# A change to a kernel

A Trainium2 kernel in Tile. Each change is traced through the code before it is run; then its result is given, and at the end why.

## The inputs

From the reference program:

~~~python
D_MODEL = 1024
BATCH = 1
SEQ = 128
DEPTH = 2
DEC_BATCH = 1
DEC_SEQ = 512
PAST_LEN = 128
GRID_W = 64
F_GROUPS = 4
F_GROUP_W = 128
F_W = F_GROUPS * F_GROUP_W
CONV_W = 512
CONV_K = 31
N_HEADS = 8
QK_NOPE = 64
QK_ROPE = 32
V_DIM = 64
QK_DIM = QK_NOPE + QK_ROPE
Q_LORA = 384
KV_LORA = 256
ROPE_BASE = 10000.0
Q_BLOCK = 128
N_BRANCH = 3
IN_COLS = F_W + 2 * CONV_W + Q_LORA + KV_LORA + QK_ROPE
D_FF = 2816
FFN_K = 3
EPS = 1e-6
kernel_name = 'hybrid_fourier_conformer_mla_prefix_dit'
~~~

The reference program's inputs, by name, type and shape:

~~~text
x_prompt: float32 [1, 128, 1024]
x_sample: float32 [1, 512, 1024]
cache_ckv: float32 [1, 2, 128, 256]
cache_krope: float32 [1, 2, 128, 32]
c: float32 [1, 1024]
c_ctx: float32 [1024]
ada_w: float32 [2, 1024, 6144]
ada_b: float32 [2, 6144]
norm1_g: float32 [2, 1024]
norm2_g: float32 [2, 1024]
w_in: float32 [2, 1024, 2208]
w_gate: float32 [2, 1024, 3072]
b_gate: float32 [2, 3072]
w_fourier: float32 [2, 512, 1024]
conv_dw: float32 [2, 31, 512]
conv_dw_b: float32 [2, 512]
conv_ln_g: float32 [2, 512]
conv_ln_b: float32 [2, 512]
w_conv_out: float32 [2, 512, 1024]
q_norm_g: float32 [2, 384]
w_q_up: float32 [2, 384, 768]
kv_norm_g: float32 [2, 256]
w_kv_up: float32 [2, 256, 1024]
qk_q_g: float32 [2, 96]
qk_k_g: float32 [2, 96]
w_mla_out: float32 [2, 512, 1024]
w_out: float32 [2, 1024, 1024]
ffn_up: float32 [2, 1024, 5632]
ffn_dw: float32 [2, 3, 5632]
ffn_dw_b: float32 [2, 5632]
ffn_down: float32 [2, 2816, 1024]
~~~

## The kernel

This version passes the check below. Parts that the changes do not touch are left out, as marked.

~~~python
import math
from contextlib import ExitStack, contextmanager
from itertools import chain
import numpy as np
import concourse.bass as bass
import concourse.tile as tile
from concourse import mybir
from concourse.masks import make_identity
F32 = mybir.dt.float32
F32R = mybir.dt.float32r
AF = mybir.ActivationFunctionType
ALU = mybir.AluOpType
AX = mybir.AxisListType
DEPTH = 2
D = 1024
NT = 640
# ... lines 17 to 19 left out
KT = 8
# ... lines 21 to 26 left out
UPW = 686
UCW = 656
# ... lines 29 to 100 left out
    for i, (key, width, split) in enumerate(plan):
# ... lines 102 to 108 left out
class Stream:
# ... lines 110 to 134 left out
            t = self.pool.tile([128, LOAD], F32, tag="raw", name=f"raw{self.next_load}", bufs=3)
# ... lines 136 to 141 left out
    def _ready_to(self, i):
        nc = self.nc
        while self.next_ready <= i and self.next_ready < len(self.plan):
# ... lines 145 to 147 left out
            key, w, split = self.plan[j]
            raw = self.loaded[gi]
            if split:
                hi = self.pool.tile([128, CH], F32R, tag="whi", name=f"whi{j}")
# ... lines 152 to 160 left out
    def get(self, *key):
        assert self.plan[self.pos][0] == key, (self.plan[self.pos][0], key)
        i = self.pos
        self.pos += 1
        self._ready_to(i)
        last = i
        while last + 1 < len(self.plan) and last < i + self.look and self.plan[last + 1][2]:
            last += 1
        self._ready_to(last)
        return self.ready.pop(i)
class Kern:
    def __init__(self, tc, ctx, A, O):
        self.tc, self.nc, self.ctx, self.A, self.O = tc, tc.nc, ctx, A, O
        nc = self.nc
        E = ctx.enter_context
        self.cst = E(tc.tile_pool(name="cst", bufs=1))
        self.lay = E(tc.tile_pool(name="lay", bufs=1))
        self.stg = E(tc.tile_pool(name="stg", bufs=4))
        self.hp = E(tc.tile_pool(name="hp", bufs=16))
        self.xp = E(tc.tile_pool(name="xp", bufs=8))
        self.ps = None
        self.dram = E(tc.tile_pool(name="dram", bufs=1, space=bass.MemoryType.DRAM))
        self.n = 0
        self.st = Stream(tc, self.stg, A["ws"], 2)
    def nm(self, s):
        self.n += 1
        return f"{s}_{self.n}"
    def psum(self):
        return self.ps.tile([128, 1024], F32, tag="ps", name=self.nm("ps"), bufs=self.nbig)
# ... lines 190 to 195 stand in the diff
            self.ps, self.nbig = p, nbig
            yield
        self.ps, self.nbig = old
    def rpool(self, name, bufs=1):
        return self.tc.tile_pool(name=self.nm(name), bufs=bufs, side="right", reuse_waits="tile")
    def lpool(self, name, bufs=1):
        return self.tc.tile_pool(name=self.nm(name), bufs=bufs, side="left", reuse_waits="tile")
    def xt(self, w=NT, dt=F32, name="x"):
        return self.xp.tile([128, NT], dt, tag="x", name=self.nm(name))
    @staticmethod
    def v2(p, n=320):
        return p.rearrange("p (a b) -> p a b", a=2)[:, :, :n]
    @staticmethod
    def halves(t):
        return t.rearrange("p (a b) -> p a b", a=2)
    def setup(self):
        nc, c, A = self.nc, self.cst, self.A
        self.x = []
        cc = c.tile([128, 8, 2], F32, name="cc")
        nc.sync.dma_start(out=cc, in_=A["cc"])
        for k in range(KT):
            t = self.xt()
            nc.sync.dma_start(out=t, in_=A["xT"][:, k, :])
            self.x.append(t)
        self.ident = c.tile([128, 128], F32, name="ident")
# ... lines 221 to 229 left out
        self.rope = c.tile([128, 4, 64], F32, name="rope")
        nc.sync.dma_start(out=self.rope, in_=A["rope"])
        th = c.tile([128, 8, 2], F32, name="cth")
        nc.scalar.activation(th, cc, AF.Tanh, scale=0.5)
        nc.vector.scalar_tensor_tensor(th, th, 1.0, cc, op0=ALU.add, op1=ALU.mult)
# ... lines 235 to 241 left out
        for _ in self.ada_gen(l, g):
            pass
    def ada_gen(self, l, g):
# ... lines 245 to 262 left out
        src = q[:, 0:512].rearrange("p (b j v) -> p j b v", b=4, j=4)[:, :, :, 0:2]
        dst = self.mods[l][:, g * 16 : (g + 1) * 16, :].rearrange("p (j b) v -> p j b v", j=4)
        ab = self.par(l, "ada_b")[:, g * 16 : (g + 1) * 16]
        abv = ab.rearrange("p (j b) -> p j b", j=4).unsqueeze(3).to_broadcast([128, 4, 4, 2])
        nc.vector.tensor_tensor(dst, src, abv, op=ALU.add)
# ... lines 268 to 278 left out
    def rstd_big(self, tmp, p, n, w=320, tables=False):
# ... lines 280 to 283 left out
        pv = self.v2(p, w)
        yv, tv = self.halves(y), self.halves(t)
        self.after(nc.scalar.activation(yv, pv, AF.Ln, scale=1.0 / n, bias=self.eps[:, 0:1]), pre)
        nc.scalar.activation(yv, yv, AF.Exp, scale=-0.5)
# ... lines 288 to 291 left out
    def rstd_small(self, pool, ss, n, shape, tag):
        nc = self.nc
        y = pool.tile(shape, F32, tag=tag + "y", name=self.nm(tag + "y"))
        t = pool.tile(shape, F32, tag=tag + "t", name=self.nm(tag + "t"))
        nc.scalar.activation(y, ss, AF.Ln, scale=1.0 / n, bias=self.eps[:, 0:1])
        nc.scalar.activation(y, y, AF.Exp, scale=-0.5)
        nc.vector.scalar_tensor_tensor(t, y, -0.5 / n, y, op0=ALU.mult, op1=ALU.mult)
        nc.vector.scalar_tensor_tensor(t, ss, n * EPS, t, op0=ALU.add, op1=ALU.mult)
        nc.vector.scalar_tensor_tensor(y, t, 1.5, y, op0=ALU.add, op1=ALU.mult)
        return y
# ... lines 302 to 318 left out
    def htile(self, name, dt=F32R):
        return self.hp.tile([128, 644], dt, tag="h", name=self.nm(name))
    def norm(self, l, which, padded):
# ... lines 322 to 324 left out
        with self.rpool("nrm") as pool:
# ... lines 326 to 331 left out
            Am = self.lay.tile([128, 8, 2], F32, tag=f"A{which}", name=self.nm("A"))
# ... lines 333 to 335 left out
            hh = [self.htile("hh") for _ in range(KT)]
            hl = [self.htile("hl") for _ in range(KT)]
# ... lines 338 to 357 left out
            def apply(k, b):
                t = tmp("nt")
                for o, e, v in segs[b]:
                    d = 0 if not padded else (1 if v == 0 else 2)
                    B = md[:, base + k, v : v + 1]
# ... lines 363 to 384 left out
    def gemm(self, p, l, kind, m, xh, xl, n=8, M=128, outs=None, start=True, stop=True):
# ... lines 386 to 388 left out
        for h in range(n // half):
            wh, wl = self.st.get(kind, l, m, h)
# ... lines 391 to 396 left out
    def gemm_multi(self, l, items, xh, xl, order, outs=None):
        if outs is None:
            outs = lambda p: [(p[:, 0:320], 0, 320), (p[:, 512:832], 320, 640)]
        w = [[self.st.get(kind, l, m, h) for h in range(2)] for _, kind, m in items]
        def run(i, k, oo):
            wh, wl = w[i][k // 4]
            c = slice((k % 4) * 128, (k % 4 + 1) * 128)
            self.mm3(oo, wh[:, c], wl[:, c], xh[k], xl[k], k == 0, k == KT - 1)
        if order == "tok":
            for b in range(2):
                for k in range(KT):
                    for i, it in enumerate(items):
                        run(i, k, [outs(it[0])[b]])
        else:
            for h in range(2):
                for i, it in enumerate(items):
                    for k in range(4 * h, 4 * h + 4):
                        run(i, k, outs(it[0]))
    def split(self, hi, lo, src):
        self.nc.scalar.copy(hi, src)
        self.nc.vector.tensor_tensor(lo, src, hi.bitcast(F32), op=ALU.subtract)
    def layer(self, l):
        nc, tc, A, O = self.nc, self.tc, self.A, self.O
        last = l == DEPTH - 1
        if l == 0:
            with self.psums(3):
                self.ada_group(0, 0)
                h = self.norm(l, 1, False)
        else:
            h = self.hnext
        if l > 0:
            xd = self.dram.tile([128, KT, NT], F32, name=f"xd{l}")
            for k in range(KT):
                nc.sync.dma_start(out=xd[:, k, :], in_=self.x[k])
# ... lines 431 to 446 stand in the diff
        if not last:
            with self.psums(3):
                self.hnext = self.norm(l + 1, 1, False)
# ... lines 450 to 456 stand in the diff
            return self.xt(name=n)
        gq = self.lay.tile([128, 96], F32, tag="gq", name=self.nm("gq"))
        pgq, pgk = self.par(l, "gq"), self.par(l, "gk")
# ... lines 460 to 475 stand in the diff
                ca = pp.tile([128, 2, 128], F32, name=self.nm("ca"))
                nc.sync.dma_start(out=ca, in_=A["cckv"][:, l])
                nc.sync.dma_start(out=krt[:, 4, :], in_=A["ckr"][:, l])
                for k in range(2):
                    self.split(ckh[k][:, 512:640], ckl[k][:, 512:640], ca[:, k, :])
                raw = []
                acc = self.xt(name="sqa")
                pk = [self.psum() for _ in range(2)]
                self.gemm_multi(l, [(pk[0], "kv", 0), (pk[1], "kv", 1)], hh, hl, "tok")
                for m, p in enumerate(pk):
                    r = self.xt(name="kvraw")
                    nc.scalar.copy(self.halves(r), self.v2(p))
                    if m == 0:
                        nc.scalar.activation(self.halves(acc), self.v2(p), AF.Square)
                    else:
                        s = self.xt(name="sq")
                        nc.scalar.activation(self.halves(s), self.v2(p), AF.Square)
                        nc.vector.tensor_tensor(acc, acc, s, op=ALU.add)
                    raw.append(r)
                p = self.psum()
                self.colsum(p, acc)
                rs = self.rstd_big(xtmp, p, 256)
                g = self.par(l, "kvng")
                for k in range(2):
                    r = raw[k]
                    nc.vector.scalar_tensor_tensor(r, r, g[:, k : k + 1], rs, op0=ALU.mult, op1=ALU.mult)
# ... lines 502 to 509 stand in the diff
                    p = self.psum()
                    self.gemm(p, l, "ql", m, hh, hl)
                    r = self.xt(name="qraw")
                    nc.scalar.copy(self.halves(r), self.v2(p))
                    if m == 0:
                        nc.scalar.activation(self.halves(acc), self.v2(p), AF.Square)
                    else:
                        s = self.xt(name="sq")
                        nc.scalar.activation(self.halves(s), self.v2(p), AF.Square)
                        nc.vector.tensor_tensor(acc, acc, s, op=ALU.add)
                    raw.append(r)
                pkr = self.psum()
                self.gemm(pkr, l, "kr", 0, hh, hl, M=32)
                p = self.psum()
# ... lines 524 to 526 left out
                for k in range(3):
                    r = raw[k]
                    nc.vector.scalar_tensor_tensor(r, r, g[:, k : k + 1], rs, op0=ALU.mult, op1=ALU.mult)
                    self.split(qlh[k], qll[k], r)
                kr = pp.tile([32, NT], F32, name=self.nm("kr"))
                nc.scalar.copy(self.halves(kr), self.v2(pkr)[0:32])
                p2 = self.psum()
                for i in range(5):
                    nc.tensor.transpose(p2[:, i * 32 : (i + 1) * 32], kr[:, i * 128 : (i + 1) * 128], self.ident[0:32, 0:32])
                nc.scalar.copy(krt[:, 0:4, :], p2[:, 0:128].rearrange("p (i c) -> p i c", i=4))
                nc.scalar.copy(krt[:, 5, :], p2[:, 128:160])
                nc.sync.dma_start(out=O["kr"][:, l], in_=krt[:, 5, :])
                ksq = pp.tile([128, 6, 32], F32, name=self.nm("ksq"))
                nc.scalar.activation(ksq, krt, AF.Square)
                kss = pp.tile([128, 6], F32, name=self.nm("kss"))
                nc.vector.tensor_reduce(kss, ksq, axis=AX.X, op=ALU.add)
                kg = pp.tile([128, 6, 32], F32, name=self.nm("kg"))
                nc.vector.tensor_tensor(kg, krt, pgk[:, 64:96].unsqueeze(1).to_broadcast([128, 6, 32]), op=ALU.mult)
                r1 = pp.tile([128, 4, 32], F32, name=self.nm("r1"))
                nc.vector.tensor_tensor(r1[:, :, 0:16], kg[:, 0:4, 16:32], self.rope[:, :, 32:48], op=ALU.mult)
# ... lines 547 to 762 stand in the diff
        cb = self.par(l, "cdb")
        acc = []
        for m in range(4):
            a = mp.tile([128, UCW], F32, tag="cacc", name=self.nm("cacc"), bufs=4)
            for t in range(NTAP):
                ws = w[:, m * NTAP + t : m * NTAP + t + 1]
                if t == 0:
                    nc.vector.tensor_scalar(a, up[m][:, 0:UCW], ws, cb[:, m : m + 1], op0=ALU.mult, op1=ALU.add)
                else:
                    nc.vector.scalar_tensor_tensor(a, up[m][:, t : t + UCW], ws, a, op0=ALU.mult, op1=ALU.add)
# ... lines 773 to 779 stand in the diff
        nc.vector.tensor_tensor(s, s, acc[3], op=ALU.add)
        p = self.psum()
        self.colsum(p, s, UCW // 2)
        mu = tmp("cmu")
        nc.scalar.activation(self.halves(mu), self.v2(p, UCW // 2), AF.Copy, scale=1.0 / 512)
        yield
        for m in range(4):
            nc.vector.tensor_tensor(acc[m], acc[m], mu, op=ALU.subtract)
        sq = self.sumsq(tmp, acc)
        p = self.psum()
        self.colsum(p, sq, UCW // 2)
        rs = self.rstd_big(tmp, p, 512, UCW // 2, tables=True)
        yield
        gh = self.lay.tile([128, 8], F32, tag="gh", name=self.nm("gh"))
        o0 = PF["lng"][0]
        nc.vector.tensor_scalar(gh, self.pf[:, l, o0 : o0 + 8], 0.5, None, op0=ALU.mult)
        for m in range(4):
            z = acc[m]
            nc.vector.scalar_tensor_tensor(z, z, gh[:, m : m + 1], rs, op0=ALU.mult, op1=ALU.mult)
            th = tmp("cth")
            nc.scalar.activation(th, z, AF.Tanh, bias=gh[:, 4 + m : 5 + m])
            nc.scalar.activation(z, z, AF.Identity, bias=gh[:, 4 + m : 5 + m])
            nc.vector.scalar_tensor_tensor(z, th, 1.0, z, op0=ALU.add, op1=ALU.mult)
# ... lines 803 to 809 stand in the diff
        nc.vector.tensor_scalar(bgh, self.par(l, "bg"), 0.5, None, op0=ALU.mult)
        with self.rpool("mix") as mp, ExitStack() as ctx:
            def r640(tag, dt=F32, bufs=1):
                return mp.tile([128, NT], dt, tag=tag, name=self.nm(tag), bufs=bufs)
# ... lines 814 to 843 stand in the diff
                    self.gate(l, r640, "gf", "wf", m, hh, hl, yh, yl, bgh[:, m : m + 1], m1[m])
                    next(ad)
                    fill(9)
                next(ad)
                oh, ol = b640(4), b640(4)
                for k in range(4):
                    self.split(oh[k], ol[k], oT[k])
                x = []
                for k in range(KT):
                    t = self.xt()
                    nc.sync.dma_start(out=t, in_=xsrc[:, k, :])
                    x.append(t)
                self.x = x
                for m in range(8):
                    t = self.gate(l, r640, "ga", "wa", m, hh, hl, oh, ol, bgh[:, 16 + m : 17 + m], None)
                    nc.vector.tensor_tensor(m1[m], m1[m], t, op=ALU.add)
                    next(ad)
                    fill(7)
                next(ad)
# ... lines 863 to 868 stand in the diff
                        mh.append(mm.tile([128, NT], F32R, tag="mh", name=self.nm("mh"), bufs=8))
                        ml.append(mm.tile([128, NT], F32R, tag="ml", name=self.nm("ml"), bufs=8))
                        t = self.gate(l, r640, "gc", "wc", m, hh, hl, U[0], U[1], bgh[:, 8 + m : 9 + m], None)
                        nc.vector.tensor_tensor(m1[m], m1[m], t, op=ALU.add)
                        self.split(mh[m], ml[m], m1[m])
                    g1h = self.lay.tile([128, 8, 2], F32, tag="g1h", name=self.nm("g1h"))
                    nc.vector.tensor_scalar(g1h, self.mods[l][:, 16:24, :], 0.5, None, op0=ALU.mult)
                    for m in range(8):
                        p = self.psum()
                        self.gemm_multi(
                            l, [(p, "wo", m)], mh, ml, "tok" if m == 7 else "k",
# ... lines 880 to 882 left out
    def addx(self, m, p, g, segs):
        for pc, xc, n, v in segs:
            xs = self.x[m][:, xc : xc + n]
            self.nc.vector.scalar_tensor_tensor(
                xs, p[:, pc : pc + n], g[:, m, v : v + 1], xs, op0=ALU.mult, op1=ALU.add
            )
    def gate(self, l, r640, gk, wk, m, hh, hl, yh, yl, bias, out):
# ... lines 890 to 892 left out
        th = r640("gt", F32, 2)
        nc.scalar.activation(self.halves(th), self.v2(p), AF.Tanh, scale=0.5, bias=bias)
# ... lines 895 to 902 left out
    def fourier(self, l, fo, hh, hl, yh, yl, r640, fill):
# ... lines 904 to 918 left out
        for i in range(5):
# ... lines 920 to 931 left out
            else:
                tp = fo.tile([128, 520], F32, tag="tp", name=self.nm("tp"))
# ... lines 934 to 937 left out
        ps = [self.psum() for _ in range(2)]
        for hf in range(2):
            for kind in ("SC", "CS")[hf]:
                wh, wl = self.st.get(kind, l, 0, hf)
# ... lines 942 to 959 left out
        for pr in range(2):
            pq = self.psum()
            Cp, Sp = self.tb[:, 130:196], self.tb[:, 196:262]
            nc.tensor.matmul(pq[:, 0:66], lhsT=wcols(tp, pr, "P"), rhs=Cp, start=True, stop=True)
# ... lines 964 to 967 left out
            for src, o, L in ((ps[pr], 0, 512), (pq, 512, 128)):
                hw = L // 2 + 1
                pc = r640("gt", F32, 2)
# ... lines 971 to 979 left out
    def ffn(self, l, h2):
        nc = self.nc
        hh, hl = h2
        bg = self.ada_gen(l + 1, 0) if l + 1 < DEPTH else iter(())
# ... lines 984 to 986 left out
        with self.rpool("ffn") as fp:
            j0 = 0
            for part, n in enumerate(PARTS):
                act = []
                for j in range(j0, j0 + n):
                    tt = []
                    up = [self.psum(), self.psum()]
# ... lines 994 to 996 left out
                    for s, kind in enumerate(("upa", "upb")):
# ... lines 998 to 1004 left out
                        nc.scalar.activation(
                            self.halves(t), self.v2(p, 322), AF.Identity,
                            scale=w[:, 3 * jj + 1 : 3 * jj + 2], bias=fb[:, jj : jj + 1],
# ... lines 1008 to 1014 left out
                    th = fp.tile([128, 644], F32, tag="fh", name=self.nm("fh"), bufs=2)
# ... lines 1016 to 1019 left out
                    a = fp.tile([128, 644], F32R, tag="ah", name=self.nm("ah"), bufs=16)
                    b = fp.tile([128, 644], F32R, tag="al", name=self.nm("al"), bufs=16)
# ... lines 1022 to 1027 left out
                for m in range(8):
# ... lines 1029 to 1032 left out
                    for oo in ([[o] for o in outs] if tok else [outs]):
                        for k in range(n):
                            wh, wl = wd[k // 4]
# ... lines 1036 to 1054 left out
def tables():
# ... lines 1056 to 1071 left out
    C, S = cs(512, 258)
    C = C.reshape(4, 128, 258).transpose(1, 0, 2).astype(np.float32)
    S = S.reshape(4, 128, 258).transpose(1, 0, 2).astype(np.float32)
# ... lines 1075 to 1080 left out
    rope = np.concatenate([c, c, -s, s], axis=1)
    rope = rope.reshape(4, 128, 64).transpose(1, 0, 2)
    return tb, C, S, np.ascontiguousarray(rope)
def pack(inp):
    f = np.float32
    I = {k: np.asarray(v) for k, v in inp.items()}
# ... lines 1087 to 1089 left out
    tb, C, S, rope = tables()
# ... lines 1091 to 1122 left out
    def chunk(key):
# ... lines 1124 to 1134 left out
        if k in full:
            w, c0 = full[k]
# ... lines 1137 to 1185 left out
def kernel(**inputs):
# ... lines 1187 to 1190 left out
    A = {
        k: nc.dram_tensor(f"in_{k}", v.shape, mybir.dt.from_np(v.dtype), kind="ExternalInput").ap()
        for k, v in arrays.items()
    }
    O = {k: nc.dram_tensor(f"out_{k}", s, F32, kind="ExternalOutput").ap() for k, s in OUTS.items()}
# ... lines 1196 to 1199 left out
~~~

## The check

Each version is built for the chip and then run in the instruction-level simulator with its race detector on. The run must end, and the outputs must be finite and agree with the reference within bounds. A version can fail by a data race, a semaphore race, a deadlock, NaN or inf, wrong values, a read of memory that it has not written, or a refusal by the build. The simulator fills memory that was never written with NaN and refuses most reads of bytes that still belong to an earlier tile. Tile gives a tile its slot at its first write; tiles of one tag take their slots in the order in which the code first writes them, while other ready work may be reordered; a deadlock over slots is found when the kernel is built.

## Change 1, to the kernel above

~~~diff
--- before.py
+++ after.py
@@ -190,6 +190,17 @@
     def psum1(self):
         return self.ps.tile([128, 512], F32, tag="ps1", name=self.nm("ps1"), bufs=8 - 2 * self.nbig)
     @contextmanager
+    def psums_att(self):
+        old = (self.ps, self.nbig)
+        with self.tc.tile_pool(name=self.nm("psp"), bufs=1, space=bass.MemoryType.PSUM, reuse_waits="tile") as p:
+            self.ps, self.nbig = p, 3
+            yield
+        self.ps, self.nbig = old
+    def psum_s(self):
+        return self.ps.tile([128, 1024], F32, tag="pss", name=self.nm("pss"), bufs=2)
+    def psum_g(self):
+        return self.ps.tile([128, 1024], F32, tag="psg", name=self.nm("psg"), bufs=1)
+    @contextmanager
     def psums(self, nbig):
         old = (self.ps, getattr(self, "nbig", 0))
         with self.tc.tile_pool(name=self.nm("psp"), bufs=1, space=bass.MemoryType.PSUM, reuse_waits="tile") as p:
@@ -431,16 +442,12 @@
             xsrc = xd
         else:
             xsrc = A["xT"]
-        oT, hd = self.attention(l, h)
-        hh, hl = [], []
-        for k in range(KT):
-            for lst, o in ((hh, 0), (hl, 8)):
-                t = self.htile("hr")
-                nc.sync.dma_start(out=t[:, 0:NT].bitcast(F32), in_=hd[:, o + k, :])
-                lst.append(t)
-        h = (hh, hl)
+        uctx = ExitStack()
+        upp = uctx.enter_context(self.lpool("up"))
+        up, oT = self.attention(l, h, upp)
         with self.psums(3):
-            self.mixers(l, h, oT, xsrc)
+            self.mixers(l, h, oT, xsrc, up, upp, uctx)
+        with self.psums(3):
             h2 = self.norm(l, 2, True)
         with self.psums(3):
             self.ffn(l, h2)
@@ -450,7 +457,7 @@
         if last:
             for k in range(KT):
                 nc.sync.dma_start(out=O["yT"][:, k, :], in_=self.x[k])
-    def attention(self, l, h):
+    def attention(self, l, h, upp):
         nc, A, O = self.nc, self.A, self.O
         hh, hl = h
         def xtmp(n):
@@ -460,16 +467,11 @@
         sc = 1.0 / math.sqrt(96.0)
         nc.vector.scalar_tensor_tensor(gq[:, 0:64], pgq[:, 0:64], sc, pgk[:, 0:64], op0=ALU.mult, op1=ALU.mult)
         nc.vector.tensor_scalar(gq[:, 64:96], pgq[:, 64:96], sc, None, op0=ALU.mult)
-        hd = self.dram.tile([128, 16, NT], F32, name=f"hd{l}")
-        for k in range(KT):
-            nc.sync.dma_start(out=hd[:, k, :], in_=hh[k][:, 0:NT].bitcast(F32))
-            nc.sync.dma_start(out=hd[:, 8 + k, :], in_=hl[k][:, 0:NT].bitcast(F32))
         with self.rpool("qkv") as qv, ExitStack() as ctx:
             qn = [qv.tile([128, 8, 96], F32, name=self.nm("qn")) for i in range(5)]
             kn = [qv.tile([128, 8, 96], F32, name=self.nm("kn")) for i in range(6)]
-            vv = [qv.tile([128, 4, 256], F32R, name=self.nm("vv")) for i in range(6)]
-            pp = ctx.enter_context(self.rpool("prep"))
-            with self.psums(4):
+            vv = [qv.tile([128, 8, 64], F32, name=self.nm("vv")) for i in range(6)]
+            with self.psums(4), self.rpool("prep") as pp:
                 ckh = [pp.tile([128, 768], F32R, name=self.nm("ckh")) for _ in range(2)]
                 ckl = [pp.tile([128, 768], F32R, name=self.nm("ckl")) for _ in range(2)]
                 krt = pp.tile([128, 6, 32], F32, name=self.nm("krt"))
@@ -502,8 +504,8 @@
                     for o, q, n in ((0, 0, 512), (512, 640, 128)):
                         self.split(ckh[k][:, q : q + n], ckl[k][:, q : q + n], r[:, o : o + n])
                     nc.sync.dma_start(out=O["ckvT"][:, l, k, :], in_=r[:, 512:640])
-                qlh = [self.htile("qlh")[:, 0:NT] for _ in range(3)]
-                qll = [self.htile("qll")[:, 0:NT] for _ in range(3)]
+                qlh = [pp.tile([128, NT], F32R, name=self.nm("qlh")) for _ in range(3)]
+                qll = [pp.tile([128, NT], F32R, name=self.nm("qll")) for _ in range(3)]
                 raw = []
                 acc = self.xt(name="sqa")
                 for m in range(3):
@@ -547,216 +549,216 @@
                 nc.vector.tensor_tensor(r1[:, :, 16:32], kg[:, 0:4, 0:16], self.rope[:, :, 48:64], op=ALU.mult)
                 nc.vector.tensor_tensor(kg[:, 0:4, :], kg[:, 0:4, :], self.rope[:, :, 0:32], op=ALU.mult)
                 nc.vector.tensor_tensor(kg[:, 0:4, :], kg[:, 0:4, :], r1, op=ALU.add)
-            ssk = pp.tile([128, 2, 6, 4], F32, name=self.nm("ssk"))
-            def kv_up(hf):
-                w = [self.st.get("kvu", l, hf, k) for k in range(2)]
-                for i in range(6):
-                    p = self.psum1()
-                    ts_ = slice(i * 128, (i + 1) * 128)
-                    for k in range(2):
-                        wh, wl = w[k][0][:, 0:512], w[k][1][:, 0:512]
-                        ah, al = ckh[k][:, ts_], ckl[k][:, ts_]
-                        for j, (a, b) in enumerate(((ah, wh), (ah, wl), (al, wh))):
-                            nc.tensor.matmul(
-                                p[:, 0:512], lhsT=a, rhs=b, start=(k == 0 and j == 0), stop=(k == 1 and j == 2)
-                            )
-                    pv = p[:, 0:512].rearrange("p (h c) -> p h c", h=4)
-                    kd = kn[i][:, 4 * hf : 4 * hf + 4, 0:64]
-                    nc.scalar.copy(kd, pv[:, :, 0:64])
-                    sq = pp.tile([128, 4, 64], F32, tag="ksq2", name=self.nm("ksq2"), bufs=1)
-                    nc.scalar.activation(sq, pv[:, :, 0:64], AF.Square)
-                    nc.vector.tensor_reduce(ssk[:, hf, i, :], sq, axis=AX.X, op=ALU.add)
-                    vd = vv[i][:, 2 * hf : 2 * hf + 2, :]
-                    pe = p[:, 0:512].rearrange("p (q e c) -> p q e c", q=2, e=2)
-                    nc.scalar.copy(vd[:, :, 0:64], pe[:, :, 0, 64:128])
-                    nc.scalar.copy(vd[:, :, 192:256], pe[:, :, 1, 64:128])
-                    nc.vector.tensor_tensor(
-                        vd[:, :, 64:128], pe[:, :, 0, 64:128], vd[:, :, 0:64].bitcast(F32), op=ALU.subtract
-                    )
-                    nc.vector.tensor_tensor(
-                        vd[:, :, 128:192], pe[:, :, 1, 64:128], vd[:, :, 192:256].bitcast(F32), op=ALU.subtract
-                    )
-                    yield
-                ssv = ssk[:, hf]
-                nc.vector.tensor_tensor(ssv, ssv, kss.unsqueeze(2).to_broadcast([128, 6, 4]), op=ALU.add)
-                rk = self.rstd_small(pp, ssv, 96, [128, 6, 4], "rk")
-                for i in range(6):
-                    kd = kn[i][:, 4 * hf : 4 * hf + 4, :]
-                    nc.gpsimd.tensor_tensor(
-                        kd[:, :, 0:64], kd[:, :, 0:64], rk[:, i, :].unsqueeze(2).to_broadcast([128, 4, 64]), op=ALU.mult
-                    )
-                    nc.gpsimd.tensor_tensor(
-                        kd[:, :, 64:96], kg[:, i, :].unsqueeze(1).to_broadcast([128, 4, 32]),
-                        rk[:, i, :].unsqueeze(2).to_broadcast([128, 4, 32]), op=ALU.mult,
-                    )
-                yield
-            def q_up(hf):
-                w = [self.st.get("qu", l, hf, k) for k in range(3)]
-                for i in range(5):
-                    p = self.psum1()
-                    ts_ = slice(i * 128, (i + 1) * 128)
-                    for k in range(3):
-                        wh, wl = w[k][0][:, 0:384], w[k][1][:, 0:384]
-                        ah, al = qlh[k][:, ts_], qll[k][:, ts_]
-                        for j, (a, b) in enumerate(((ah, wh), (ah, wl), (al, wh))):
-                            nc.tensor.matmul(
-                                p[:, 0:384], lhsT=a, rhs=b, start=(k == 0 and j == 0), stop=(k == 2 and j == 2)
-                            )
-                    pv = p[:, 0:384].rearrange("p (h c) -> p h c", h=4)
-                    sq = pp.tile([128, 4, 96], F32, tag="qsq", name=self.nm("qsq"), bufs=1)
-                    nc.scalar.activation(sq, pv, AF.Square)
-                    ss = pp.tile([128, 4], F32, tag="qss", name=self.nm("qss"), bufs=2)
-                    nc.vector.tensor_reduce(ss, sq, axis=AX.X, op=ALU.add)
-                    rq = self.rstd_small(pp, ss, 96, [128, 4], "rq")
-                    qd = qn[i][:, 4 * hf : 4 * hf + 4, :]
-                    nc.vector.tensor_tensor(qd, pv, rq.unsqueeze(2).to_broadcast([128, 4, 96]), op=ALU.mult)
-                    nc.vector.tensor_tensor(qd, qd, gq.unsqueeze(1).to_broadcast([128, 4, 96]), op=ALU.mult)
-                    if i < 4:
-                        qr = qd[:, :, 64:96]
-                        t = pp.tile([128, 4, 32], F32, tag="qrt", name=self.nm("qrt"), bufs=2)
-                        rp = self.rope[:, i, :].unsqueeze(1)
+                ssk = pp.tile([128, 2, 6, 4], F32, name=self.nm("ssk"))
+                def kv_up(hf):
+                    w = [self.st.get("kvu", l, hf, k) for k in range(2)]
+                    for i in range(6):
+                        p = self.psum()
+                        ts_ = slice(i * 128, (i + 1) * 128)
+                        for k in range(2):
+                            wh, wl = w[k][0][:, 0:512], w[k][1][:, 0:512]
+                            ah, al = ckh[k][:, ts_], ckl[k][:, ts_]
+                            for j, (a, b) in enumerate(((ah, wh), (ah, wl), (al, wh))):
+                                nc.tensor.matmul(
+                                    p[:, 0:512], lhsT=a, rhs=b, start=(k == 0 and j == 0), stop=(k == 1 and j == 2)
+                                )
+                        pv = p[:, 0:512].rearrange("p (h c) -> p h c", h=4)
+                        kd = kn[i][:, 4 * hf : 4 * hf + 4, 0:64]
+                        nc.scalar.copy(kd, pv[:, :, 0:64])
+                        sq = pp.tile([128, 4, 64], F32, tag="ksq2", name=self.nm("ksq2"), bufs=1)
+                        nc.scalar.activation(sq, pv[:, :, 0:64], AF.Square)
+                        nc.vector.tensor_reduce(ssk[:, hf, i, :], sq, axis=AX.X, op=ALU.add)
+                        nc.scalar.copy(vv[i][:, 4 * hf : 4 * hf + 4, :], pv[:, :, 64:128])
+                        yield
+                    ssv = ssk[:, hf]
+                    nc.vector.tensor_tensor(ssv, ssv, kss.unsqueeze(2).to_broadcast([128, 6, 4]), op=ALU.add)
+                    rk = self.rstd_small(pp, ssv, 96, [128, 6, 4], "rk")
+                    for i in range(6):
+                        kd = kn[i][:, 4 * hf : 4 * hf + 4, :]
                         nc.gpsimd.tensor_tensor(
-                            t[:, :, 0:16], qr[:, :, 16:32], rp[:, :, 32:48].to_broadcast([128, 4, 16]), op=ALU.mult
+                            kd[:, :, 0:64], kd[:, :, 0:64], rk[:, i, :].unsqueeze(2).to_broadcast([128, 4, 64]), op=ALU.mult
                         )
                         nc.gpsimd.tensor_tensor(
-                            t[:, :, 16:32], qr[:, :, 0:16], rp[:, :, 48:64].to_broadcast([128, 4, 16]), op=ALU.mult
+                            kd[:, :, 64:96], kg[:, i, :].unsqueeze(1).to_broadcast([128, 4, 32]),
+                            rk[:, i, :].unsqueeze(2).to_broadcast([128, 4, 32]), op=ALU.mult,
                         )
-                        nc.gpsimd.tensor_tensor(qr, qr, rp[:, :, 0:32].to_broadcast([128, 4, 32]), op=ALU.mult)
-                        nc.gpsimd.tensor_tensor(qr, qr, t, op=ALU.add)
                     yield
-            with self.psums(2):
-                for gen in (kv_up(0), kv_up(1), q_up(0)):
+                def q_up(hf):
+                    w = [self.st.get("qu", l, hf, k) for k in range(3)]
+                    for i in range(5):
+                        p = self.psum()
+                        ts_ = slice(i * 128, (i + 1) * 128)
+                        for k in range(3):
+                            wh, wl = w[k][0][:, 0:384], w[k][1][:, 0:384]
+                            ah, al = qlh[k][:, ts_], qll[k][:, ts_]
+                            for j, (a, b) in enumerate(((ah, wh), (ah, wl), (al, wh))):
+                                nc.tensor.matmul(
+                                    p[:, 0:384], lhsT=a, rhs=b, start=(k == 0 and j == 0), stop=(k == 2 and j == 2)
+                                )
+                        pv = p[:, 0:384].rearrange("p (h c) -> p h c", h=4)
+                        sq = pp.tile([128, 4, 96], F32, tag="qsq", name=self.nm("qsq"), bufs=1)
+                        nc.scalar.activation(sq, pv, AF.Square)
+                        ss = pp.tile([128, 4], F32, tag="qss", name=self.nm("qss"), bufs=2)
+                        nc.vector.tensor_reduce(ss, sq, axis=AX.X, op=ALU.add)
+                        rq = self.rstd_small(pp, ss, 96, [128, 4], "rq")
+                        qd = qn[i][:, 4 * hf : 4 * hf + 4, :]
+                        nc.vector.tensor_tensor(qd, pv, rq.unsqueeze(2).to_broadcast([128, 4, 96]), op=ALU.mult)
+                        nc.vector.tensor_tensor(qd, qd, gq.unsqueeze(1).to_broadcast([128, 4, 96]), op=ALU.mult)
+                        if i < 4:
+                            qr = qd[:, :, 64:96]
+                            t = pp.tile([128, 4, 32], F32, tag="qrt", name=self.nm("qrt"), bufs=2)
+                            rp = self.rope[:, i, :].unsqueeze(1)
+                            nc.gpsimd.tensor_tensor(
+                                t[:, :, 0:16], qr[:, :, 16:32], rp[:, :, 32:48].to_broadcast([128, 4, 16]), op=ALU.mult
+                            )
+                            nc.gpsimd.tensor_tensor(
+                                t[:, :, 16:32], qr[:, :, 0:16], rp[:, :, 48:64].to_broadcast([128, 4, 16]), op=ALU.mult
+                            )
+                            nc.gpsimd.tensor_tensor(qr, qr, rp[:, :, 0:32].to_broadcast([128, 4, 32]), op=ALU.mult)
+                            nc.gpsimd.tensor_tensor(qr, qr, t, op=ALU.add)
+                        yield
+                for gen in (kv_up(0), kv_up(1), q_up(0), q_up(1)):
                     for _ in gen:
                         pass
-                oT = self.attend(qn, kn, vv, q_up(1))
-        return oT, hd
-    def attend(self, qn, kn, vv, bg):
+            with self.psums_att():
+                oT = self.attend(qn, kn, vv)
+                up = self.glu(l, upp, hh, hl)
+        return up, oT
+    def attend(self, qn, kn, vv):
         nc = self.nc
         oT = [self.xt(name="oT") for _ in range(4)]
         with self.rpool("att") as at:
-            def T(t):
-                return t.rearrange("p (a b) -> p a b", a=2)
-            qk, Ps, po = {}, {}, {}
-            def tp_q(hd):
-                qh = self.htile("qh")[0:96, 0:512]
-                ql = self.htile("ql")[0:96, 0:512]
+            qk, Ps, pts = {}, {}, {}
+            def tp(hd, part):
                 p = self.psum1()
-                for i in range(4):
-                    nc.tensor.transpose(p[0:96, i * 128 : (i + 1) * 128], qn[i][:, hd, :], self.ident)
-                self.split(qh, ql, p[0:96, :])
-                qk[hd] = [qh, ql]
-            def tp_k(hd):
-                kh = at.tile([96, 896], F32R, tag="kh", name=self.nm("kh"), bufs=2)
-                kl = at.tile([96, 896], F32R, tag="kl", name=self.nm("kl"), bufs=2)
-                p = self.psum1()
-                for i in range(4):
-                    nc.tensor.transpose(p[0:96, i * 128 : (i + 1) * 128], kn[i][:, hd, :], self.ident)
-                self.split(kh[:, 0:512], kl[:, 0:512], p[0:96, :])
-                qk[hd] += [kh, kl]
-            def tp_r(hd):
-                qh, ql, kh, kl = qk[hd]
-                p = self.psum1()
-                for i, src in enumerate((kn[4], kn[5], qn[4])):
-                    nc.tensor.transpose(p[0:96, i * 128 : (i + 1) * 128], src[:, hd, :], self.ident)
-                self.split(kh[:, 512:896], kl[:, 512:896], p[0:96, 0:384])
-            def softmax(src, n):
-                mx = at.tile([128, 1], F32, tag="mx", name=self.nm("mx"), bufs=4)
-                nc.vector.tensor_reduce(mx, src, axis=AX.XY if n == NT else AX.X, op=ALU.max, negate=True)
-                if n < NT:
-                    P = at.tile([128, 128], F32, tag="P1", name=self.nm("P"), bufs=2)
+                if part == 0:
+                    qh = at.tile([96, 512], F32R, tag="qh", name=self.nm("qh"), bufs=3)
+                    ql = at.tile([96, 512], F32R, tag="ql", name=self.nm("ql"), bufs=3)
+                    src, dst = qn[0:4], (qh, ql)
+                    qk[hd] = [qh, ql]
+                elif part == 1:
+                    kh = at.tile([96, 896], F32R, tag="kh", name=self.nm("kh"), bufs=3)
+                    kl = at.tile([96, 896], F32R, tag="kl", name=self.nm("kl"), bufs=3)
+                    src, dst = kn[0:4], (kh[:, 0:512], kl[:, 0:512])
+                    qk[hd] += [kh, kl]
                 else:
-                    self.alt = not self.alt
-                    P = self.htile("P", F32)[:, 0:NT] if self.alt else self.xt(name="P")
-                sm = at.tile([128, 1], F32, tag="sm", name=self.nm("sm"), bufs=4)
-                dst = P[:, 0:n] if n < NT else self.halves(P)
-                nc.scalar.activation(dst, src, AF.Exp, bias=mx[:, 0:1], accum_out=sm[:, 0:1])
-                rc = at.tile([128, 1], F32, tag="rc", name=self.nm("rc"), bufs=4)
+                    kh, kl = qk[hd][2:]
+                    src, dst = (kn[4], kn[5], qn[4]), (kh[:, 512:896], kl[:, 512:896])
+                for i, t in enumerate(src):
+                    nc.tensor.transpose(p[0:96, i * 128 : (i + 1) * 128], t[:, hd, :], self.ident)
+                self.split(dst[0], dst[1], p[0:96, 0 : 128 * len(src)])
+            def softmax(P, src, dst, mx):
+                sm = at.tile([128, 1], F32, tag="sm", name=self.nm("sm"), bufs=6)
+                nc.scalar.activation(dst, src, AF.Exp, bias=mx, accum_out=sm[:, 0:1])
+                rc = at.tile([128, 1], F32, tag="rc", name=self.nm("rc"), bufs=6)
                 nc.vector.reciprocal(rc, sm)
-                nc.gpsimd.tensor_scalar(P[:, 0:n], P[:, 0:n], rc[:, 0:1], 1.0, op0=ALU.mult, op1=ALU.mult)
-                return P
-            def score(hd, i):
-                qh, ql, kh, kl = qk[hd]
+                nc.gpsimd.tensor_scalar(P, P, rc[:, 0:1], 1.0, op0=ALU.mult, op1=ALU.mult)
+            def score(j, i):
                 if i < 4:
-                    p = self.psum()
-                    for j, (a, b) in enumerate(((qh, kh), (qh, kl), (ql, kh))):
-                        for c in range(2):
-                            nc.tensor.matmul(
-                                p[:, c * 512 : c * 512 + 320], lhsT=a[:, i * 128 : (i + 1) * 128],
-                                rhs=b[:, c * 320 : c * 320 + 320], start=(j == 0), stop=(j == 2),
-                            )
-                    Ps[hd, i] = softmax(self.v2(p), NT)
+                    for hd in (2 * j, 2 * j + 1):
+                        qh, ql, kh, kl = qk[hd]
+                        p = self.psum_s()
+                        for n, (a, b) in enumerate(((qh, kh), (qh, kl), (ql, kh))):
+                            for c in range(2):
+                                nc.tensor.matmul(
+                                    p[:, c * 512 : c * 512 + 320], lhsT=a[:, i * 128 : (i + 1) * 128],
+                                    rhs=b[:, c * 320 : c * 320 + 320], start=(n == 0), stop=(n == 2),
+                                )
+                        mx = at.tile([128, 1], F32, tag="mx", name=self.nm("mx"), bufs=6)
+                        nc.vector.tensor_reduce(mx, self.v2(p), axis=AX.XY, op=ALU.max, negate=True)
+                        P = self.ptile(at)
+                        softmax(P, self.v2(p), self.halves(P), mx[:, 0:1])
+                        Ps[hd, i] = P
                 else:
                     p = self.psum1()
-                    for j, (a, b) in enumerate(((kh, kh), (kh, kl), (kl, kh))):
+                    for u, hd in enumerate((2 * j, 2 * j + 1)):
+                        kh, kl = qk[hd][2:]
+                        for n, (a, b) in enumerate(((kh, kh), (kh, kl), (kl, kh))):
+                            nc.tensor.matmul(
+                                p[:, u * 256 : (u + 1) * 256], lhsT=a[:, 768:896], rhs=b[:, 512:768],
+                                start=(n == 0), stop=(n == 2),
+                            )
+                    pv = p.rearrange("p (u c) -> p u c", u=2)[:, :, 128:256]
+                    mx = at.tile([128, 2], F32, tag="mx2", name=self.nm("mx"), bufs=2)
+                    nc.vector.tensor_reduce(mx, pv, axis=AX.X, op=ALU.max, negate=True)
+                    P = self.ptile(at)
+                    for u in range(2):
+                        c = P[:, u * 128 : (u + 1) * 128]
+                        softmax(c, pv[:, u, :], c, mx[:, u : u + 1])
+                    Ps[j, 4] = P
+            def ptr(j, i):
+                t = at.tile([128, 1280], F32, tag="pt", name=self.nm("pt"), bufs=2)
+                if i < 4:
+                    A, B = Ps[2 * j, i], Ps[2 * j + 1, i]
+                    for n, src in enumerate((A, B)):
+                        p = self.psum1()
+                        for b in range(4):
+                            nc.tensor.transpose(p[:, b * 128 : (b + 1) * 128], src[:, b * 128 : (b + 1) * 128], self.ident)
+                        (nc.scalar.copy, nc.vector.tensor_copy)[n](t[:, n * 512 : (n + 1) * 512], p)
+                    p = self.psum1()
+                    for n, src in enumerate((A, B)):
+                        nc.tensor.transpose(p[:, n * 128 : (n + 1) * 128], src[:, 512:640], self.ident)
+                    nc.vector.tensor_copy(t[:, 1024:1280], p[:, 0:256])
+                else:
+                    p = self.psum1()
+                    for n in range(2):
+                        nc.tensor.transpose(p[:, n * 128 : (n + 1) * 128], Ps[j, 4][:, n * 128 : (n + 1) * 128], self.ident)
+                    nc.scalar.copy(t[:, 0:256], p[:, 0:256])
+                pts[j, i] = t
+            def pv(j, i):
+                t = pts[j, i]
+                p = self.psum1()
+                nb = 5 if i < 4 else 1
+                for b in range(nb):
+                    for n in range(2):
+                        if i < 4:
+                            r = t[:, n * 512 + b * 128 : n * 512 + (b + 1) * 128] if b < 4 else t[:, 1024 + n * 128 : 1152 + n * 128]
+                        else:
+                            r = t[:, n * 128 : (n + 1) * 128]
                         nc.tensor.matmul(
-                            p[:, 0:256], lhsT=a[:, 768:896], rhs=b[:, 512:768], start=(j == 0), stop=(j == 2)
+                            p[n * 64 : (n + 1) * 64, 0:128], lhsT=vv[b if i < 4 else 5][:, 2 * j + n, :], rhs=r,
+                            start=(b == 0), stop=(b == nb - 1),
                         )
-                    Ps[hd, i] = softmax(p[:, 128:256], 128)
-            pts = {}
-            def ptr(hd, b):
-                pt = self.psum1()
-                if b < 5:
-                    for i in range(4):
-                        nc.tensor.transpose(
-                            pt[:, i * 128 : (i + 1) * 128], Ps[hd, i][:, b * 128 : (b + 1) * 128], self.ident
-                        )
-                    ph = at.tile([128, 512], F32R, tag="ph", name=self.nm("ph"), bufs=2)
-                    pl = at.tile([128, 512], F32R, tag="pl", name=self.nm("pl"), bufs=2)
-                    self.split(ph, pl, pt)
-                    pts[hd, b] = (ph, pl)
-                else:
-                    nc.tensor.transpose(pt[:, 0:128], Ps[hd, 4][:, 0:128], self.ident)
-                    pp_ = at.tile([128, 256], F32R, tag="pp", name=self.nm("pp"), bufs=1)
-                    self.split(pp_[:, 0:128], pp_[:, 128:256], pt[:, 0:128])
-                    pts[hd, b] = pp_
-            def pv(hd, b):
-                odd = hd % 2
-                v = vv[b][:, hd // 2, odd * 128 : odd * 128 + 128]
-                if b < 5:
-                    if b == 0:
-                        po[hd] = self.psum1()
-                    for j, r in enumerate(pts[hd, b]):
-                        nc.tensor.matmul(po[hd], lhsT=v, rhs=r, start=(b == 0 and j == 0), stop=(b == 4 and j == 1))
-                else:
-                    po[hd, 5] = self.psum1()
-                    nc.tensor.matmul(po[hd, 5][:, 0:256], lhsT=v, rhs=pts[hd, b], start=True, stop=True)
-            def evac(hd, samp):
-                odd = hd % 2
-                a, c = (slice(64, 128), slice(0, 64)) if odd else (slice(0, 64), slice(64, 128))
-                dst = oT[hd // 2]
-                t = at.tile([128, 512], F32, tag="ot", name=self.nm("ot"), bufs=1)
-                if samp:
-                    p = po[hd]
-                    nc.scalar.copy(dst[a, 0:512], p[c])
-                    nc.scalar.copy(t[a], p[a])
-                    nc.gpsimd.tensor_tensor(dst[a, 0:512], dst[a, 0:512], t[a], op=ALU.add)
-                else:
-                    p = po[hd, 5]
-                    nc.scalar.copy(t[a, 0:256], p[c, 0:256])
-                    nc.vector.tensor_tensor(t[a, 0:256], p[a, 0:256], t[a, 0:256], op=ALU.add)
-                    nc.vector.tensor_tensor(dst[a, 512:640], t[a, 0:128], t[a, 128:256], op=ALU.add)
-            self.alt = False
+                nc.scalar.copy(oT[j][:, i * 128 : (i + 1) * 128], p[:, 0:128])
+            steps = [(j, i) for j in range(4) for i in range(5)]
             for hd in range(2):
-                tp_q(hd)
-                tp_k(hd)
-                tp_r(hd)
-            for i in range(5):
-                score(0, i)
-            for hd in range(8):
-                for i in range(6):
-                    if hd < 7 and i < 5:
-                        score(hd + 1, i)
-                    ptr(hd, i)
-                    if i > 0:
-                        pv(hd, i - 1)
-                    next(bg, None)
-                    if hd < 6 and i in (1, 3, 5):
-                        (tp_q, tp_k, tp_r)[i // 2](hd + 2)
-                pv(hd, 5)
-                evac(hd, True)
-                evac(hd, False)
+                for part in range(3):
+                    tp(hd, part)
+            score(*steps[0])
+            for s, (j, i) in enumerate(steps):
+                if s + 1 < len(steps):
+                    score(*steps[s + 1])
+                ptr(j, i)
+                pv(j, i)
+                if j < 3 and i < 3:
+                    tp(2 * j + 2, i)
+                    tp(2 * j + 3, i)
         return oT
-    def conv_gen(self, l, mp, up, U):
+    def ptile(self, at):
+        self.alt = (getattr(self, "alt", -1) + 1) % 5
+        if self.alt == 0:
+            return at.tile([128, NT], F32, tag="P", name=self.nm("P"), bufs=1)
+        return self.xt(name="P")
+    def glu(self, l, upp, hh, hl):
+        nc = self.nc
+        up = []
+        for m in range(4):
+            u = upp.tile([128, UPW], F32, tag="up", name=self.nm("up"), bufs=4)
+            for c0, c1 in ((0, 15), (527, 542), (670, 686)):
+                nc.gpsimd.memset(u[:, c0:c1], 0.0)
+            p = self.psum_g()
+            self.gemm_multi(l, [(p, "g", m)], hh, hl, "k")
+            th = upp.tile([128, NT], F32, tag="gth", name=self.nm("gth"), bufs=1)
+            nc.scalar.activation(self.halves(th), self.v2(p), AF.Tanh, scale=0.5)
+            p = self.psum_g()
+            self.gemm_multi(l, [(p, "a", m)], hh, hl, "k")
+            for pc, tc_, n, uc in ((0, 0, 320, 15), (512, 320, 192, 335), (704, 512, 128, 542)):
+                nc.vector.scalar_tensor_tensor(
+                    u[:, uc : uc + n], th[:, tc_ : tc_ + n], 1.0, p[:, pc : pc + n], op0=ALU.add, op1=ALU.mult
+                )
+            up.append(u)
+        return up
+    def conv_gen(self, l, mp, upp, up, U):
         nc = self.nc
         w = self.lay.tile([128, 124], F32, tag="cdwh", name=self.nm("cdwh"))
         nc.vector.tensor_scalar(w, self.par(l, "cdw"), 0.5, None, op0=ALU.mult)
@@ -773,7 +775,7 @@
                 yield
             acc.append(a)
         def tmp(n):
-            return mp.tile([128, UPW], F32, tag="up", name=self.nm(n), bufs=5)[:, 0:UCW]
+            return upp.tile([128, UPW], F32, tag="up", name=self.nm(n), bufs=4)[:, 0:UCW]
         s = tmp("cs")
         nc.vector.tensor_tensor(s, acc[0], acc[1], op=ALU.add)
         nc.vector.tensor_tensor(s, s, acc[2], op=ALU.add)
@@ -803,7 +805,7 @@
             for o, q, n in ((0, 0, 512), (527, 512, 128)):
                 self.split(U[0][m][:, q : q + n], U[1][m][:, q : q + n], z[:, o : o + n])
             yield
-    def mixers(self, l, h, oT, xsrc):
+    def mixers(self, l, h, oT, xsrc, up, upp, uctx):
         nc, tc = self.nc, self.tc
         hh, hl = h
         bgh = self.lay.tile([128, 24], F32, tag="bgh", name=self.nm("bgh"))
@@ -814,30 +816,15 @@
             def b640(n):
                 return [r640("b", F32R, 16) for _ in range(n)]
             U = (b640(4), b640(4))
-            up = []
-            cp = ctx.enter_context(self.rpool("cnv"))
-            for m in range(4):
-                u = cp.tile([128, UPW], F32, tag="up", name=self.nm("up"), bufs=5)
-                for c0, c1 in ((0, 15), (527, 542), (670, 686)):
-                    nc.gpsimd.memset(u[:, c0:c1], 0.0)
-                pg, pa = self.psum(), self.psum()
-                self.gemm_multi(l, [(pg, "g", m), (pa, "a", m)], hh, hl, "k")
-                th = r640("gt", F32, 2)
-                nc.scalar.activation(self.halves(th), self.v2(pg), AF.Tanh, scale=0.5)
-                p = pa
-                for pc, tc_, n, uc in ((0, 0, 320, 15), (512, 320, 192, 335), (704, 512, 128, 542)):
-                    nc.vector.scalar_tensor_tensor(
-                        u[:, uc : uc + n], th[:, tc_ : tc_ + n], 1.0, p[:, pc : pc + n], op0=ALU.add, op1=ALU.mult
-                    )
-                up.append(u)
-            bg = self.conv_gen(l, cp, up, U)
+            cp = ctx.enter_context(self.lpool("cnv"))
+            bg = self.conv_gen(l, cp, upp, up, U)
             def fill(n):
                 for _ in range(n):
                     next(bg, None)
             yh, yl = b640(4), b640(4)
             with self.lpool("fo") as fo:
                 self.fourier(l, fo, hh, hl, yh, yl, r640, fill)
-            with self.lpool("m1") as lp:
+            with self.rpool("m1") as lp:
                 ad = chain(self.ada_gen(l, 1), self.ada_gen(l, 2))
                 m1 = [lp.tile([128, NT], F32, tag="m1", name=self.nm("m1"), bufs=8) for _ in range(8)]
                 for m in range(8):
@@ -863,6 +850,7 @@
                 for _ in bg:
                     pass
                 ctx.close()
+                uctx.close()
                 with self.rpool("mm") as mm:
                     mh, ml = [], []
                     for m in range(8):
~~~

### Trace

1. Hunks in order.
 - `psums_att`, `psum_s`, `psum_g`: new PSUM pool with tags `pss` (2 bufs), `psg` (1), and `ps1` with `nbig` 3.
 - `layer`: the reload of h from DRAM goes, a left pool `up` opens before attention, and `norm` gets its own `psums(3)`.
 - `attention`: the `hd` spill goes, `vv` becomes F32 `[128, 8, 64]`, `prep` lives only inside `psums(4)`, and `qlh`/`qll` move from tag `h` to `prep`.
 - `kv_up`, `q_up`: `psum1()` becomes `psum()`, and all four generators are drained before attend.
 - `attend`: rewritten over head pairs. `qh`, `ql`, `kh`, `kl` have 3 bufs, `pt` 2, `P` 1, and the rest of the P tiles use tag `x`.
 - `glu`: moved out of mixers into attention.
 - `conv_gen`: temporaries take tag `up`, 4 bufs instead of 5.
 - `mixers`: `cnv` moves left, `m1` moves right, and `uctx.close()` is added.

2. PSUM sum. A `[128, 1024]` F32 tile is 4 KiB, or two 2 KiB banks. `pss` takes 4 banks and `psg` 2. `ps1` has `bufs=8 - 2 * self.nbig` = 2 slots of one bank. The total is 8 banks, which is what the Trainium skill's PSUM page gives per partition. In `psums(4)`, `psum1` would have 0 bufs, but `kv_up` and `q_up` now call `psum()`. This place closes.

3. Weight stream. `get` asserts `self.plan[self.pos][0] == key`. The old order was kvu 0, kvu 1, qu 0, qu 1, then per m: g h0, g h1, a h0, a h1. The new calls drain kv_up(0), kv_up(1), q_up(0), q_up(1), and `glu` asks for g then a per m. The sequence is identical, so the assert holds.

4. Does anything overwrite h now that it is no longer spilled? `hh` and `hl` hold all 16 slots of `hp` until mixers. The diff removes every visible `htile` use in attention and attend (`qlh`, `qll`, `qh`, `ql`, P). The next writer is `norm(l, 2, True)`, after mixers. It closes.

5. SBUF in attend, bytes per partition.
 - Old: qkv 11·3072 + 6·4096 = 58368; prep about 22.7 KB, still open; att 14336 + 8192 + 1024 + 2048 + 1024 = 26624. About 107.7 KB.
 - New: qkv 33792 + 12288 = 46080; att 12288 + 21504 + 10240 + 2560 = 46592; up 4·2744 + 2560 = 13536. About 106.2 KB.
 
 The peak here does not grow. In mixers, 5·2744 becomes 4·2744 + 2560, also smaller. The left order is up, cnv, fo, closed fo, cnv, up; the right order is mix, m1, mm. Both are last in, first out.

6. `pv` in PSUM: do two open groups in one bank clear each other? The outputs are `p[n * 64 : (n + 1) * 64, 0:128]`, with n=0 in quadrants 0 and 1 and n=1 in quadrants 2 and 3. The PSUM page says a start flag clears the bank only on the quadrants that the matmul writes, so the groups are independent. In score i=4, u=0 ends before u=1 starts, and finished data is not cleared. Indices: block b<4 at `n * 512 + b * 128`, block 4 at `1024 + n * 128`, with vv[0..4] for keys 0:640 and vv[5] for the second sequence. These match.

7. Tag `x`: 8 slots. Each P pair is read last by its `ptr`, so at most four P tiles must be live together, beside up to four `oT`. Every fifth P goes to the one-slot `P` tag, and four consecutive indices never hold two multiples of 5. Eight slots suffice.

8. Tags `qh` and `kh`, 3 slots. The prologue fills heads 0 and 1. Trips, with `score(*steps[s + 1])` first:
 - s=0: score(0,1), ptr(0,0), pv(0,0), tp(2,0), tp(3,0).
 - s=1: score(0,2), ptr, pv, tp(2,1), tp(3,1).
 - s=2: score(0,3), ptr, pv, tp(2,2), tp(3,2).
 - s=3: score(0,4), and so on.
 
 tp(2,0) takes the third `qh` slot. tp(3,0) needs a fourth, so its `split` waits for `qh` of head 0 or 1, last read in score(0,3). Is that a cycle? tp(3,0) holds one `ps1` slot. Scores with i<4 take no `ps1` slot; they use `pss`, and `x` or `P` for their P tiles. Score(0,2) and score(0,3) need P indices 4 to 7: 5 reuses the `P` slot after ptr(0,0), and 4, 6 and 7 fit in tag `x`, where at most P 1 to 4, 6, 7 and oT[0] make seven. So score(0,3) can run ahead and `qh` is released. This one opens without a cycle.

9. The same question for `kh`. tp(2,1) takes the third slot of `kh` and `kl`. tp(3,1) transposes into a `ps1` tile; its `self.split(dst[0], dst[1], ...)` needs a fourth `kh`. The last reader of `kh` for heads 0 and 1 is score(0,4): `lhsT=a[:, 768:896], rhs=b[:, 512:768]` over `hd in (2 * j, 2 * j + 1)`. No slot is released before those matmuls. The `ps1` slot of tp(3,1) therefore stays held until score(0,4) has run.

10. Where does score(0,4) write? `p = self.psum1()`, tag `ps1`, two slots. Tiles of a tag are first written in code order, and the order after tp(3,1) is: three tiles of ptr(0,2), one of pv(0,2), tp(2,2), tp(3,2), three of ptr(0,3), one of pv(0,3) are candidates around score(0,4). Since score comes first in trip s=3, score(0,4) precedes ptr(0,3) but follows tp(3,2). The second slot passes through ptr(0,2), pv(0,2) and tp(2,2), which all drain (head 2 has its `kh`). Then tp(3,2) takes it: its transposes read only kn[4], kn[5], qn[4]. Its split writes `kh[:, 512:896]` of head 3, a tile that still has no slot.

11. State at that point: `ps1` slot one is held by tp(3,1), slot two by tp(3,2), and both splits wait for a `kh` slot. All three `kh` slots are held by heads 0, 1 and 2; heads 0 and 1 wait for score(0,4), and score(0,4) waits for a `ps1` slot. Reordering other ready work cannot help, because score(0,4) may not take `ps1` before tp(3,2). The `glu` work uses `psg` and releases neither tag.

12. `conv_gen` temporaries with 4 slots: `up` tiles are dead once their taps end, and the visible temporaries need few at once; the body of `sumsq` is left out.

13. Ranking: PSUM, stream, SBUF total, group flags and indices show no fault. The cycle over `kh` and `ps1` in the first head pair follows from code order and fixed slot counts on every schedule, and it is met while the kernel is built. The forecast is a deadlock over slots.

Verdict before the run: it deadlocks (chance of passing: 5 in 100).

### Result

The version deadlocked.

~~~text
DeadlockException: Deadlock detected!
Tile bgh_1600_14400 (needed by I-14401, InstTensorScalarPtr from kernel.py::812) is waiting for a slot of tag 'bgh' of pool 'lay' (bufs=1); all of that tag's slots are held by bgh_567_3120.
Tile cdwh_1622_14488 (needed by I-14489, InstTensorScalarPtr from kernel.py::764) is waiting for a slot of tag 'cdwh' of pool 'lay' (bufs=1); all of that tag's slots are held by cdwh_589_3208.
Tile gh_1734_16293 (needed by I-16294, InstTensorScalarPtr from kernel.py::797) is waiting for a slot of tag 'gh' of pool 'lay' (bufs=1); all of that tag's slots are held by gh_701_5013.
Tile hh_785_6783 (needed by I-6799, InstMemset from kernel.py::352) is waiting for a slot of tag 'h' of pool 'hp' (bufs=16); all of that tag's slots are held by hh_27_228, hh_28_229, hh_29_230, hh_30_231, hh_31_232, hh_32_233, hh_33_234, hh_34_235, hl_35_236, hl_36_237, hl_37_238, hl_38_239, hl_39_240, hl_40_241, hl_41_242, hl_42_243.
Tile kh_278_1578 (needed by I-1584, InstTensorCopy from kernel.py::427) is waiting for a slot of tag 'kh' of pool 'att_213' (bufs=3); all of that tag's slots are held by kh_218_1364, kh_225_1388, kh_275_1569.
Tile ps1_297_1657 (needed by I-1658, InstMatmult from kernel.py::677) is waiting for a slot of tag 'ps1' of pool 'psp_208' (bufs=2); all of that tag's slots are held by ps1_277_1577, ps1_296_1651.
Tile raw39_3377 (needed by I-3378, InstDMACopy from kernel.py::137) is waiting for a slot of tag 'raw' of pool 'stg' (bufs=3); all of that tag's slots are held by raw36_3176, raw37_3245, raw38_3311.
Tile whi73_3217 (needed by I-3219, InstTensorCopy from kernel.py::153) is waiting for a slot of tag 'whi' of pool 'stg' (bufs=4); all of that tag's slots are held by whi69_3054, whi70_3060, whi71_3148, whi72_3178.
If the tiles on a line above must be live at the same time, raise bufs= for their tag or give some of them another tag.
  line 1184, in kernel: with tile.TileContext(nc) as tc:
~~~

## Trying a fix

Steps 9 to 11 found it. `kh_278` is head 3's tile; `kh_218`, `kh_225`, `kh_275` belong to heads 0, 1, 2. `ps1_277` and `ps1_296` are tp(3,1) and tp(3,2), blocking score(0,4)'s `ps1_297`. Head 3 must follow score(0,4); order needs no extra SBUF.

~~~diff
--- before.py
+++ after.py
@@ -733,5 +733,7 @@
                 if j < 3 and i < 3:
                     tp(2 * j + 2, i)
-                    tp(2 * j + 3, i)
+                if j < 3 and i == 3:
+                    for part in range(3):
+                        tp(2 * j + 3, part)
         return oT
     def ptile(self, at):
~~~

Trip i=3 begins with `score(j, 4)`, the last reader of both old `kh` tiles, and the old `qh` tiles are read last by `score(j, 3)`. Only then does head 2j+3 take slots; all its parts precede `score(j+1, 0)` in trip i=4. Three slots then suffice for every pair, with no added space. The remaining risk is a second fault behind the deadlock, in the `up` temporaries, the pool closings or the unsplit `pv` groups; none shows in the printed lines. Chance of passing: 77 in 100.

The patched version passed the check.

The run confirms that the cycle is gone and that no second fault stops the check; the patched version was not run on a chip. The patch cures the fault and keeps the rewrite. It gives up early preparation of the odd head. "Head 3 must follow score(0,4)" is too wide. The split of part 0 writes only `qh` and `ql`, whose last readers need no `ps1` slot. The cycle needs parts 1 and 2 both ahead of `score(0,4)`, each holding one of the two `ps1` slots. By the same slot count, moving part 2 alone behind `score(0,4)` would leave that score a slot; this was not run.

## Why change 1 failed

The tiles that hold all the slots of a tag must not all wait for work that must first obtain a slot of that tag, later in code order. The order of first writes comes from the statement of the check. Before the change two `kh` slots were enough, because `tp_k` refilled them only for `hd + 2`, after every score of head `hd` had been written.

On a chip. The build stops while the instructions are being ordered, so no program exists and nothing reaches a chip.

The trace in hindsight. The forecast was right, and by the true cause. Steps 9 to 11 decided it and hold against the message and the run. Step 8's finding that `qh` opens without a cycle fits a message that lists no `qh` wait. Step 12 left the body of `sumsq` open, and step 3 inferred the weight plan from the earlier kernel's order. The patched version leaves those lines as they were and passes, which settles both for the check, together with the PSUM, SBUF and group-flag closures.

To carry over. When a prefetch is moved ahead of the last reader of a slot it needs, list that reader's own tiles, and check that the waiting prefetches do not together hold every slot of a tag that the reader must still obtain later in code order.
